# A change to a kernel

A Trainium2 kernel in raw Bass. Each change is traced through the code before it is run; then its result is given, and at the end why.

## The inputs

From the reference program:

~~~python
D_MODEL = 1024
BATCH = 1
SEQ = 512
DEPTH = 1
MEM_LEN = 256
HG_HEADS = 4
HG_KEY_DIM = 128
HG_VAL_DIM = 128
HG_KW = HG_HEADS * HG_KEY_DIM
HG_VW = HG_HEADS * HG_VAL_DIM
HG_CHUNK = 64
ATT_Q_HEADS = 8
ATT_KV_HEADS = 2
ATT_GROUP = ATT_Q_HEADS // ATT_KV_HEADS
ATT_HEAD_DIM = 64
ATT_QW = ATT_Q_HEADS * ATT_HEAD_DIM
ATT_KVW = ATT_KV_HEADS * ATT_HEAD_DIM
WINDOW = 128
ATT_BLOCK = 128
ROPE_THETA = 500000.0
ROT_DIM = ATT_HEAD_DIM // 4
MEM_HEADS = 4
MEM_HEAD_DIM = D_MODEL // MEM_HEADS
D_FF = 2816
CONV_WIDTH = 3
NORM_EPS = 1e-6
IN_SPLITS = (HG_KW, HG_KW, HG_KW, HG_VW, HG_VW, ATT_QW, ATT_KVW, ATT_KVW, D_MODEL, D_MODEL)
IN_COLS = sum(IN_SPLITS)
SPLIT_IDX = [int(c) for c in np.cumsum(IN_SPLITS)[:-1]]
DEPTH_2 = 2
N_EVEN = (DEPTH_2 + 1) // 2
N_ODD = DEPTH_2 // 2
POOL_WINDOWS = (2, 4, 8, 16)
POOL_GROUPS = len(POOL_WINDOWS)
POOL_DIM = D_MODEL // 2
POOL_GROUP_DIM = POOL_DIM // POOL_GROUPS
MLA_HEADS = 8
QK_NOPE_DIM = D_MODEL // 16
Q_BLOCK = 128
def setup_inputs(seed=0):
    out = dict(first_inputs(seed))
    for name, value in second_inputs(seed + 1).items():
        if name != "x":
            out[name + "_2"] = value
    return out
def setup_inputs(seed=0):
    import zlib
    import numpy as np
    out = dict(_drawn_inputs(seed))
    spreads = {}
    factors = {'norm_mix': 3.517,
     'hg_norm': 5.359,
     'attn_sink': 64.0,
     'norm_mem': 8.0,
     'norm_mem_kv': 8.0,
     'norm_ffn': 2.682,
     'conv_b': 7.71,
     'a_q_a_norm_2': 8.0,
     'a_kv_a_norm_2': 5.766,
     'a_q_head_norm_2': 8.0,
     'a_k_head_norm_2': 8.0,
     'ffn2_norm_2': 7.688,
     'a_pool_scale_2': 7.448}
    for name, (base, spread) in spreads.items():
        noise = np.random.default_rng([zlib.crc32(name.encode()), seed]).standard_normal(out[name].shape)
        drawn = base * np.exp(spread * noise) if base else spread * noise
        out[name] = __import__('jax').numpy.asarray(drawn.astype(out[name].dtype))
    for name, factor in factors.items():
        out[name] = (out[name] * factor).astype(out[name].dtype)
    return out
~~~

## The kernel

This version passes the check below. Parts that the changes do not touch are left out, as marked.

~~~python
from contextlib import ExitStack
import numpy as np
import concourse.bass as bass
from concourse import mybir
F32 = mybir.dt.float32
F32R = mybir.dt.float32r
U8 = mybir.dt.uint8
I32 = mybir.dt.int32
ALU = mybir.AluOpType
ACT = mybir.ActivationFunctionType
AX = mybir.AxisListType
P = 128
S = 512
D = 1024
# ... lines 15 to 17 left out
FT = FF // P
# ... lines 19 to 23 left out
MEM_HEADS, MEM_D = 4, 256
MLA_HEADS, MLA_NOPE, MLA_ROPE, MLA_V = 8, 64, 32, 64
MLA_QK = MLA_NOPE + MLA_ROPE
# ... lines 27 to 42 left out
C0, T0 = {}, {}
_c = _t = 0
for _name, _n, _m in PHASES:
    C0[_name], T0[_name] = _c, _t
# ... lines 47 to 53 left out
for _name, _n in [("norm_mix", 8), ("norm_mem", 8), ("norm_mem_kv", 8), ("norm_ffn", 8), ("final_norm", 8),
                  ("ffn1_0", 8), ("ffn1_1", 8), ("mix_0", 8), ("mix_1", 8), ("ffn2_0", 8), ("ffn2_1", 8),
                  ("hg_norm", 4), ("conv_b", 22), ("conv_w0", 22), ("conv_w1", 22), ("conv_w2", 22),
                  ("q_a_norm", 3), ("kv_a_norm", 2), ("q_head", 1), ("k_head", 1), ("k_rope", 1), ("eps_qk", 1), ("pool_scale", 4),
                  ("cc_w0", 8), ("cc_w1", 8), ("cc_w2", 8), ("sink", 8), ("lb0", 8), ("lb1", 8),
                  ("inv_freq", 1), ("rot_sign", 1), ("eps", 1), ("eps_sq", 1), ("both", 8), ("root", 8)]:
    COL[_name] = _at
    _at += _n
NPAR = _at
# ... lines 63 to 69 stand in the diff
def row(tensor, i):
    if isinstance(i, int):
        return tensor[:, i, :]
# ... lines 73 to 77 left out
def free(ap, offset, dims):
    return bass.AP(tensor=ap.tensor, offset=ap.offset + offset, ap=[ap.ap[0]] + dims)
def build(nc, stream, x_in, mem_in, pos_in, par_in, const_in, out):
    ctx = ExitStack()
    with ctx:
        TILE = 4 * S
# ... lines 84 to 88 left out
        def place(name, offset, shape, dt=F32):
            return nc.alloc_sbuf_tensor_at(name, shape, dt, offset=offset)
        H_AT, XH_AT, XL_AT = take(KT * TILE), take(KT * TILE), take(KT * TILE)
        W_AT = [take(4 * CW) for _ in range(6)]
        HID = take(2 * FT * TILE)
        TMP = take(2 * 4 * (S + 8) + 2 * TILE)
# ... lines 95 to 112 left out
        ROPE = take(2 * TILE)
# ... lines 114 to 170 left out
        pm_hi = place("pm_hi", TMP, [P, 2, S], F32R)
        pm_lo = place("pm_lo", TMP + 2 * TILE, [P, 2, S], F32R)
        mo_hi = place("mo_hi", hid(28), [P, KT, S], F32R)
        mo_lo = place("mo_lo", hid(36), [P, KT, S], F32R)
        PAD = 8
        u_p = place("u_p", hid(0), [P, 4, PAD + S])
        lat = place("lat", hid(5), [P, 6, S])
        lat_hi = place("lat_hi", hid(11), [P, 5, S], F32R)
        lat_lo = place("lat_lo", hid(16), [P, 5, S], F32R)
        lat_q2 = place("lat_q2", hid(21), [P, 5, S])
        lat_r = place("lat_r", hid(29), [P, 2, S])
# ... lines 182 to 188 stand in the diff
        causal, twice, sel = pc2[:, 0:P], pc2[:, P:2 * P], pc2[:, 2 * P:2 * P + 224]
        rope = place("rope", ROPE, [P, S])
        ident_r, causal_r = place("ident_r", ROPE + TILE, [P, P], F32R), place("causal_r", ROPE + TILE + 4 * P, [P, P], F32R)
        cat_hi = [place("cat_hi0", hid(36), [P, 4, S], F32R), place("cat_hi1", hid(20), [P, 4, S], F32R)]
        cat_lo = [place("cat_lo0", hid(40), [P, 4, S], F32R), place("cat_lo1", hid(25), [P, 4, S], F32R)]
        q_h = place("q_h", XH_AT, [P, MLA_HEADS, S])
        k_h = place("k_h", XL_AT, [P, MLA_HEADS, S])
        hd_q = [place(f"hd_q{e}", hid(tile), [P, S]) for e, tile in enumerate((34, 35, 8, 9))]
        hd_r, rq = sq, rstd[:, 0:4 * MLA_HEADS]
# ... lines 198 to 207 left out
        ps = nc.alloc_psum_tensor("ps", [P, 8, S], F32)
# ... lines 209 to 211 left out
        hi_ready, lo_ready = sem("hi_ready"), sem("lo_ready")
        chunk_done = sem("chunk_done")
        acc_evac = sem("acc_evac")
# ... lines 215 to 247 left out
        rope2_landed, lat_sq, lat_stat, lat_std, lat_recip, lat_n, lat_hi_ready, lat_ready = (
            sem("rope2_landed"), sem("lat_sq"), sem("lat_stat"), sem("lat_std"), sem("lat_recip"), sem("lat_n"), sem("lat_hi_ready"), sem("lat_ready"))
        u_pad, pool_step, pl_hi_ready, pl_ready, mla_tile, cat0_hi, cat0_ready = (
            sem("u_pad"), sem("pool_step"), sem("pl_hi_ready"), sem("pl_ready"), sem("mla_tile"), sem("cat0_hi"), sem("cat0_ready"))
        mla_const, t5_ready, kr_sum, kr_copied = sem("mla_const"), sem("t5_ready"), sem("kr_sum"), sem("kr_copied")
        hd_sq, hd_stat, hd_std, hd_rstd = sem("hd_sq"), sem("hd_stat"), sem("hd_std"), sem("hd_rstd")
# ... lines 254 to 261 left out
        def pc(name, i, n=1):
            k = COL[name] + i
            return par[:, k:k + n] if isinstance(k, int) else par[:, bass.ds(k, n)]
        def cc(name, n):
            return const_in[:, CCOL[name]:CCOL[name] + n]
        UPS = {f"up{i}": i for i in range(5)}
        FOLLOWED = {
            "mix_out": "norm_mem", "mem_o": "norm_ffn", "down0": "both", "down1": "mix_0",
            "a_out": "ffn2_0", "down2": "ffn1_1", "down3": "mix_1", "c_out": "ffn2_1", "down4": None}
        SCALE = {"mix_out": 1.0, "mem_o": 1.0, "down0": 1.0, "down1": 0.5, "a_out": 1.0, "down2": 0.5, "down3": 0.5,
# ... lines 272 to 279 left out
        def mla_done(engine, i):
            if i in MLA_LAST:
                engine.wait_ge(chunk_done, C0["mla"] + MLA_LAST.index(i) + 1)
            else:
                engine.wait_ge(mla_tile, i + 1 - sum(m < i for m in MLA_LAST))
# ... lines 285 to 290 left out
        WINDOW_BANKS = [[2, 3, 4], [0, 1, 5]]
# ... lines 292 to 315 left out
        def _(sp):
            def load(c, slot):
                src = stream[c] if isinstance(c, int) else stream[bass.ds(c, 1)].rearrange("a p n -> p (a n)")
# ... lines 319 to 337 left out
        def _(act):
            def split_hi(c):
                n, reg = c
                if isinstance(reg, int) and n + reg >= CHUNKS:
                    return
                slot = n % 2
                act.wait_ge(landed[slot], reg * 8 + 16 * (n // 2 + slot))
                if n >= 2:
                    act.wait_ge(chunk_done, reg + (n - 1))
                act.activation(w_hi[slot][:, :], stage[slot][:, :], ACT.Copy).then_inc(hi_ready, 1)
# ... lines 348 to 350 left out
            def residual(name):
                r0, t0, c0 = XR0[name], T0[name], C0[name]
                gain = FOLLOWED[name]
                per = 6 if name.startswith("down") else 2
                def step(it):
                    for pair in range(2):
                        for k in range(per // 2):
                            split_hi((c0 + 2 + pair * (per // 2) + k, it * per))
                        for e in range(2):
                            m = 2 * pair + e
                            if gain:
                                act.wait_ge(acc_evac, it * 4 + t0 + m + 1)
                                act.activation(row(x_hi, it * 4 + m), row(h, it * 4 + m), ACT.Copy,
                                               scale=pc(gain, it * 4 + m)).then_inc(x_hi_ready, 1)
                            if name == "down0":
                                act.wait_ge(both_ss, past(it * 4 + m))
                                act.activation(sq_b[:, e, :], row(h, it * 4 + m), ACT.Square,
                                               scale=pc("root", it * 4 + m)).then_inc(both_sq, 1)
# ... lines 369 to 373 left out
            def up(name):
                c0, t0, f0, conv = C0[name], T0[name], FT * UPS[name], name == "up0"
# ... lines 376 to 483 left out
            def exponentials(v):
                j, p = v // 2, v % 2
                act.wait_ge(wa_max, 2 * v + 2)
                for n in range(BLK):
                    b, c = WINDOW_AT[n]
                    w = len(WINDOW_OF[n]) * P
                    act.activation(w_s[p][:, b, c:c + w], ps[:, WINDOW_BANKS[p][b], c:c + w], ACT.Exp,
                                   bias=small[:, 4 * p + n:4 * p + n + 1], accum_out=small[:, 8 + 4 * p + n:9 + 4 * p + n])
                act.activation(small[:, 16 + 4 * p:20 + 4 * p], small[:, 4 * p:4 * p + 4], ACT.Exp,
                               bias=pc("sink", j + 4 * p)).then_inc(wa_exp, 1)
            def turned(v):
                p = v % 2
                act.wait_ge(wa_turned, v + 1)
                act.activation(w_pT[p][:, 2, :], ps[:, WINDOW_BANKS[p][2], :], ACT.Copy).then_inc(wa_pT_act, 1)
            def out_hi(j):
                act.wait_ge(wa_back, j + 1)
                act.activation(att_hi[:, j, :], ps[:, 7, :], ACT.Copy).then_inc(wa_hi, 1)
# ... lines 501 to 504 left out
            act.activation(va[:, :, :], ps[:, 7, :].rearrange("p (a n) -> p a n", a=BLK), ACT.Copy).then_inc(va_ready, 1)
# ... lines 506 to 514 left out
            def mem_rounded(a, b):
                for k in range(a, b):
                    act.wait_ge(mem_n, k + 1)
                    act.activation(mem_hi[:, k, :], mem_t[:, k % 2, :], ACT.Copy).then_inc(mem_hi_ready, 1)
            c0 = C0["merge"]
            for j in range(4):
                split_hi((c0 + 2 + j, 0))
                for e in range(2):
                    act.wait_ge(mrg_sum, 2 * j + e + 1)
                    act.activation(mrg_hi[:, 2 * j + e, :], gates(j)[1][:, e, :], ACT.Copy).then_inc(mrg_hi_ready, 1)
# ... lines 525 to 528 left out
            act.activation(mem_r, ps[:, 5, 0:MEM], ACT.Sqrt, bias=pc("eps", 0), scale=1.0 / D).then_inc(mem_std, 1)
            mem_rounded(0, KT)
            residual("mix_out")
            def mem_chunks(name, to):
                c0, t0, n0 = C0[name], T0[name], 0 if name == "mem_k" else 4
                def step(it):
                    for j in range(2):
# ... lines 536 to 538 left out
                        act.activation(to(it * 2 + j), ps[:, b:b + 2, 0:MEM], ACT.Copy).then_inc(mem_kv, 1)
# ... lines 540 to 544 left out
            def q_rounded(u):
# ... lines 546 to 548 left out
                act.activation(qm_hi[u % 2][:, :, :], qm[:, :, :], ACT.Copy).then_inc(qm_hi_ready, 1)
            def exponentials(u):
                e = u % 2
                act.wait_ge(ma_max, u * 2 + 2)
                for n in range(BLK):
                    ins = act.activation(m_p[e][:, n, :], ps[:, 4 + n // 2, (n % 2) * MEM:(n % 2 + 1) * MEM], ACT.Exp,
                                         bias=small[:, 4 * e + n:4 * e + n + 1], scale=MEM_D ** -0.5,
# ... lines 556 to 569 left out
            for u in range(MEM_HEADS):
                more = u + 1 < MEM_HEADS
                act.wait_ge(ma_turned, u + 1)
                act.activation(pm_hi[:, :, :], ps[:, 6:8, :], ACT.Copy).then_inc(pm_hi_ready, 1)
# ... lines 574 to 578 left out
                act.activation(mo_hi[:, 2 * u:2 * u + 2, :], ps[:, 6:8, :], ACT.Copy).then_inc(ma_hi, 1)
                if more:
                    divided(u + 1)
                if u + 2 < MEM_HEADS:
                    split_hi((c0 + 4 + u, 0))
# ... lines 584 to 588 left out
            act.activation(both_sum, ps[:, 5, :], ACT.Sqrt, bias=pc("eps_sq", 0), scale=1.0 / D).then_inc(std_ready, 1)
            up("up1")
            stat(NS0["renorm"])
            residual("down1")
# ... lines 593 to 599 stand in the diff
            split_hi((c0 + 3, 0))
            act.wait_ge(rope2_landed, 48)
            act.activation(ident_r[:, :], ident, ACT.Copy).then_inc(mla_const, 1)
            act.activation(causal_r[:, :], causal, ACT.Copy).then_inc(mla_const, 1)
            split_hi((c0 + 4, 0))
            def head_square(i):
                mla_done(act, 8 + i)
                act.wait_ge(hd_stat, 2 + i // 4)
                act.activation(hd_q[i % 4][:, :], ps[:, (t0 + 8 + i) % 4, :], ACT.Square).then_inc(hd_sq, 1)
# ... lines 609 to 612 left out
            act.activation(hd_q[1][:, :], lat[:, 5, :], ACT.Square).then_inc(hd_sq, 1)
            for i in (1, 0):
                act.wait_ge(lat_stat, 2 - i)
# ... lines 616 to 624 stand in the diff
                if i == 3:
                    act.wait_ge(hd_stat, 1)
# ... lines 627 to 644 stand in the diff
            act.wait_ge(hd_stat, 4)
            act.wait_ge(hd_rsplit, 1)
            act.activation(hd_r[:, :], ps[:, 5, :], ACT.Sqrt, bias=pc("eps_qk", 0)).then_inc(hd_std, 1)
            split_hi((c0 + 8, 0))
            def exponentials(v):
                e = v % 2
                act.wait_ge(la_max, 2 * v + 2)
                for n in range(BLK):
                    b, c = CAUSAL_AT[n + 1]
                    w = (n + 1) * P
                    ins = act.activation(l_p[e][:, b, c:c + w], ps[:, 3 * e + b, c:c + w], ACT.Exp, bias=small[:, 4 * e + n:4 * e + n + 1],
                                         scale=rq[:, 8 * n + v:8 * n + v + 1], accum_out=small[:, 8 + 4 * e + n:9 + 4 * e + n])
                ins.then_inc(la_exp, 1)
            def turned(v):
                e = v % 2
                act.wait_ge(la_turned, v + 1)
                act.activation(l_pT[e][:, 1, :], ps[:, 3 * e + 1, :], ACT.Copy).then_inc(la_pT_act, 1)
            def out_hi(pair):
# ... lines 663 to 668 stand in the diff
                    exponentials(v + 1)
                if v >= 3 and v % 2:
                    out_hi(v // 2 - 1)
                if 1 <= v < 5:
                    act.activation(cat_hi[0][:, v - 1, :], u_p[:, v - 1, PAD:PAD + S], ACT.Copy).then_inc(cat0_hi, 1)
                if v == 5:
                    split_hi((c0 + 9, 0))
            out_hi(3)
            residual("a_out")
            stat(NS0["a_out"])
# ... lines 679 to 685 left out
            def conv_mix(it):
                for j in range(2):
                    for k in range(3):
                        split_hi((c0 + 2 + 3 * j + k, it * 6))
                    for e in range(2):
                        act.wait_ge(cz_ready, it * 4 + 2 * j + e + 1)
                        act.activation(row(cc_hi, it * 4 + 2 * j + e), cv[:, e, :], ACT.Copy).then_inc(cc_hi_ready, 1)
# ... lines 693 to 698 left out
        def _(dve):
            for at_start in (rec_ready, mo_ready, mrg_ready, f_ready):
                dve.sem_inc(at_start, 1)
            def split_lo(c):
                n, reg = c
                if isinstance(reg, int) and n + reg >= CHUNKS:
                    return
                slot = n % 2
                dve.wait_ge(hi_ready, reg + (n + 1))
                dve.tensor_tensor(w_lo[slot][:, :], stage[slot][:, :], w_hi[slot][:, :].bitcast(F32),
                                  ALU.subtract).then_inc(lo_ready, 1)
# ... lines 710 to 713 left out
            def residual(name):
                r0, t0, c0, n0 = XR0[name], T0[name], C0[name], N0[name]
                gain, scale = FOLLOWED[name], SCALE[name]
                per = 6 if name.startswith("down") else 2
                def step(it):
                    for pair in range(2):
# ... lines 720 to 724 left out
                        for e in range(2):
# ... lines 726 to 729 left out
                            dve.scalar_tensor_tensor(hm, ps[:, (t0 + m) % 4, :], scale, hm, ALU.mult, ALU.add).then_inc(acc_evac, 1)
                        split_lo((last + 2, it * per))
                        for e in range(2):
                            m = 2 * pair + e
                            if gain:
                                dve.wait_ge(x_hi_ready, it * 4 + (r0 + m + 1))
                                dve.scalar_tensor_tensor(row(x_lo, it * 4 + m), row(h, it * 4 + m), pc(gain, it * 4 + m),
                                                         row(x_hi, it * 4 + m).bitcast(F32), ALU.mult, ALU.subtract).then_inc(x_ready, 1)
# ... lines 738 to 742 left out
            def up(name):
                c0, t0, f0, conv = C0[name], T0[name], FT * UPS[name], name == "up0"
                def step(it):
                    dve.wait_ge(chunk_done, it * 2 + (c0 + 1))
                    for e in range(2):
                        dve.tensor_tensor(gate_b[:, e, 1:1 + S], ps[:, (t0 + e) % 4, :], rstd[:, :], ALU.mult).then_inc(acc_evac, 1)
                    split_lo((c0 + 2, it * 2))
                    dve.wait_ge(f_ready, past(it * 2 + f0))
                    if conv:
                        for e in range(2):
                            f = it * 2 + e
                            g = gate_b[:, e, :]
                            dve.wait_ge(acc_evac, it * 4 + (t0 + e + 1))
                            dve.tensor_scalar(up_b[:, e, :], g[:, 1:1 + S], pc("conv_w1", f), pc("conv_b", f), ALU.mult, ALU.add).then_inc(conv_step, 1)
                            dve.wait_ge(conv_step, it * 6 + 3 * e + 1)
                            dve.scalar_tensor_tensor(up_b[:, e, :], g[:, 0:S], pc("conv_w0", f), up_b[:, e, :], ALU.mult, ALU.add).then_inc(conv_step, 1)
                            dve.wait_ge(conv_step, it * 6 + 3 * e + 2)
                            dve.scalar_tensor_tensor(up_b[:, e, :], g[:, 2:2 + S], pc("conv_w2", f), up_b[:, e, :], ALU.mult, ALU.add).then_inc(conv_step, 1)
                    dve.wait_ge(chunk_done, it * 2 + (c0 + 2))
                    for e in range(2):
                        if conv:
                            dve.wait_ge(silu_ready, it * 2 + (f0 + e + 1))
                        dve.tensor_tensor(up_b[:, e, :], ps[:, (t0 + 2 + e) % 4, :], rstd[:, :], ALU.mult).then_inc(acc_evac, 1)
# ... lines 766 to 802 left out
            c0, t0 = C0["qf"], T0["qf"]
# ... lines 804 to 869 left out
            def ls_heads(it):
# ... lines 871 to 904 left out
                for level in range(9):
                    for e in range(2):
                        a_diag = free(A[e][:, :, :], 0, [[S + P, BLK], [1, P]])
                        bank = 4 + 2 * e + level % 2
# ... lines 909 to 991 left out
            t0 = T0["kv_a"]
# ... lines 993 to 1026 left out
            c0, t0 = C0["merge"], T0["merge"]
# ... lines 1028 to 1054 left out
            def mem_chunks(name, to, hi):
                c0, t0, n0 = C0[name], T0[name], 0 if name == "mem_k" else 4
# ... lines 1057 to 1069 left out
            def q_normed(u):
# ... lines 1071 to 1074 left out
                dve.tensor_tensor(qm[:, :, :], ps[:, b:b + 2, :], free(rstd[:, :], 0, [[0, 2], [1, S]]), ALU.mult).then_inc(acc_evac, 2)
            def q_rest(u):
                dve.wait_ge(acc_evac, t2 + 2 * u + 2)
                dve.wait_ge(qm_hi_ready, u + 1)
                dve.tensor_tensor(qm_lo[u % 2][:, :, :], qm[:, :, :], qm_hi[u % 2][:, :, :].bitcast(F32), ALU.subtract).then_inc(qm_ready, 1)
# ... lines 1080 to 1096 left out
            for u in range(MEM_HEADS):
# ... lines 1098 to 1101 left out
                dve.tensor_tensor(pm_lo[:, :, :], ps[:, 6:8, :], pm_hi[:, :, :].bitcast(F32), ALU.subtract).then_inc(ma_pT, 1)
# ... lines 1103 to 1107 left out
                for d in range(2):
                    dve.tensor_tensor(mo_lo[:, 2 * u + d, :], ps[:, 6 + d, :], mo_hi[:, 2 * u + d, :].bitcast(F32),
                                      ALU.subtract).then_inc(mo_ready, 1)
# ... lines 1111 to 1128 left out
            c0, t0 = C0["a_in"], T0["a_in"]
            def a_in(j, split=True):
                dve.wait_ge(chunk_done, c0 + j + 1)
                for e in range(2):
                    i = 2 * j + e
                    target = lat[:, i, :] if i < 6 else u_p[:, i - 6, PAD:PAD + S]
                    dve.tensor_tensor(target, ps[:, (t0 + i) % 4, :], rstd[:, :], ALU.mult).then_inc(acc_evac, 1)
# ... lines 1136 to 1139 left out
            dve.wait_ge(rope2_landed, 48)
            dve.wait_ge(acc_evac, t0 + 6)
            dve.scalar_tensor_tensor(t5[:, :], lat[:, 5, :], pc("k_rope", 0), rope[:, :], ALU.mult, ALU.mult).then_inc(t5_ready, 1)
# ... lines 1143 to 1146 left out
            def lat_rest(n, i):
                dve.wait_ge(lat_hi_ready, n + 1)
                dve.tensor_tensor(lat_lo[:, i, :], lat[:, i, :], lat_hi[:, i, :].bitcast(F32), ALU.subtract).then_inc(lat_ready, 1)
# ... lines 1150 to 1156 left out
            lat_rest(0, 3)
            lat_rest(1, 4)
            dve.wait_ge(lat_recip, 2)
# ... lines 1160 to 1167 stand in the diff
                    dve.wait_ge(hd_sq, 2 + i)
                elif 8 <= i < 16:
# ... lines 1170 to 1176 stand in the diff
                    ins = dve.tensor_copy(v_mla[:, i - 4, :], src)
                elif i < 16:
                    ins = dve.scalar_tensor_tensor(q_h[:, i - 8, :], src, pc("q_head", 0), rope[:, :], ALU.mult, ALU.mult)
                else:
                    ins = dve.tensor_scalar(u_p[:, i - 16, PAD:PAD + S], src, pc("pool_scale", i - 16), None, ALU.mult)
                ins.then_inc(acc_evac, 1)
# ... lines 1183 to 1213 stand in the diff
                return (small[:, 56 + 4 * e:60 + 4 * e], small[:, 4 * e:4 * e + 4], small[:, 8 + 4 * e:12 + 4 * e],
                        small[:, 24 + 4 * e:28 + 4 * e])
            def maxima(v):
                e = v % 2
                mx, nm, _, _ = cols(e)
                for bank, blocks in enumerate(SCORE_BANKS):
                    dve.wait_ge(la_scores, 3 * v + bank + 1)
# ... lines 1221 to 1224 left out
                if v == 0:
                    dve.wait_ge(hd_rstd, 2)
                dve.wait_ge(la_max, 2 * v + 1)
                dve.scalar_tensor_tensor(nm, mx, -1.0, free(rq, v, [[MLA_HEADS, BLK]]), ALU.mult, ALU.mult).then_inc(la_max, 1)
# ... lines 1229 to 1239 left out
            def out_divided(v):
# ... lines 1241 to 1244 left out
                dve.tensor_tensor(o_t[v // 2 % 2][:, :, half:half + MLA_V], ps[:, 6, :].rearrange("p (a n) -> p a n", a=BLK)[:, :, half:half + MLA_V],
                                  free(rd, 0, [[1, BLK], [0, MLA_V]]), ALU.mult).then_inc(la_ot, 1)
            def out_lo(pair):
                dve.wait_ge(la_hi, pair + 1)
                dve.tensor_tensor(cat_lo[1][:, pair, :], ps[:, 7, :], cat_hi[1][:, pair, :].bitcast(F32), ALU.subtract).then_inc(cat1_ready, 1)
            maxima(0)
            maxima(1)
# ... lines 1252 to 1257 stand in the diff
                if v:
                    out_divided(v - 1)
                if v == 3:
                    split_lo((C0["mla"] + 3, 0))
                if v + 2 < MLA_HEADS:
# ... lines 1263 to 1265 left out
                if v == 6:
                    split_lo((C0["mla"] + 4, 0))
            out_divided(MLA_HEADS - 1)
# ... lines 1269 to 1279 left out
            def conv_taps(it, j):
                for e in range(2):
# ... lines 1282 to 1284 left out
                    dve.tensor_scalar(y, u[:, 2:2 + S], pc("cc_w2", f), None, ALU.mult).then_inc(cv_step, 1)
                    dve.wait_ge(cv_step, it * 12 + (6 * j + 3 * e + 1))
                    dve.scalar_tensor_tensor(y, u[:, 1:1 + S], pc("cc_w1", f), y, ALU.mult, ALU.add).then_inc(cv_step, 1)
                    dve.wait_ge(cv_step, it * 12 + (6 * j + 3 * e + 2))
                    dve.scalar_tensor_tensor(y, u[:, 0:S], pc("cc_w0", f), y, ALU.mult, ALU.add).then_inc(cv_step, 1)
            def conv_mix(it):
                for j in range(2):
# ... lines 1292 to 1299 left out
                    for e in range(2):
                        f = it * 4 + 2 * j + e
                        dve.wait_ge(cc_hi_ready, it * 4 + 2 * j + e + 1)
                        dve.tensor_tensor(row(cc_lo, f), cv[:, e, :], row(cc_hi, f).bitcast(F32), ALU.subtract).then_inc(cc_ready, 1)
# ... lines 1304 to 1309 left out
        def _(pool):
# ... lines 1311 to 1336 left out
            def up(name):
                t0, f0 = T0[name], FT * UPS[name]
                def step(it):
                    for e in range(2):
                        pool.wait_ge(silu_ready, it * 2 + (f0 + e + 1))
                        pool.wait_ge(acc_evac, it * 4 + (t0 + 2 + e + 1))
# ... lines 1343 to 1383 left out
            for m in range(KT):
                pool.tensor_scalar(h[:, m, :], h[:, m, :], pc("final_norm", m), None, ALU.mult).then_inc(renormed, 1)
# ... lines 1386 to 1391 left out
            pool.wait_ge(chunk_done, C0["a_in"])
            pool.memset(u_p[:, :, 0:PAD], 0.0)
# ... lines 1394 to 1399 stand in the diff
                    return u_p[:, g, cut]
                n = slice(g.start, g.stop) if i % 2 else slice(g.start + 3, g.stop + 3)
                return win[:, n, cut]
            for i in range(4):
                if i:
                    pool.wait_ge(pool_step, i)
                g = slice(i, 4)
                pool.tensor_tensor(window(i + 1, g), window(i, g), window(i, g, 1 << i), ALU.add).then_inc(pool_step, 1)
# ... lines 1408 to 1420 stand in the diff
            up("up3")
            sums("down3")
# ... lines 1423 to 1437 left out
        def _(pe):
# ... lines 1439 to 1447 left out
            def begin(c, t, n, reg_c=0, reg_t=0):
                pe.wait_ge(lo_ready, reg_c + (c + 1))
# ... lines 1450 to 1475 left out
            def linear(name, x, ready=None, n=None, before=None, width=S):
                c0, t0 = C0[name], T0[name]
# ... lines 1478 to 1489 left out
            def down(name):
                c0, t0, f0 = C0[name], T0[name], FT * UPS["up" + name[4:]]
                def pair(j, it):
                    t = t0 + 2 * j
                    for i in range(3):
                        c = c0 + 3 * j + i
                        pe.wait_ge(lo_ready, it * 6 + (c + 1))
# ... lines 1497 to 1510 left out
            def first(c):
                for k in range(KT):
                    if c == 0:
                        pe.wait_ge(x_ready, k + 1)
                    if k % 2 == 0:
                        pe.wait_ge(lo_ready if k == 6 else first_lo, c + 1 if k == 6 else 3 * c + k // 2 + 1)
# ... lines 1517 to 1539 left out
            def ls_heads(it):
# ... lines 1541 to 1544 left out
                for level in range(LEVELS):
                    w = 1 << (level - 1) if level else 0
                    for e in range(2):
                        bank = 4 + 2 * e + level % 2
# ... lines 1549 to 1619 left out
            def scores(v):
# ... lines 1621 to 1631 left out
                for b, blocks in enumerate(WINDOW_ORDER):
                    bank = WINDOW_BANKS[p][b]
# ... lines 1634 to 1807 left out
            pe.wait_ge(rope2_landed, 48)
# ... lines 1809 to 1812 left out
            pe.matmul(ps[:, 4, :], sel[:, 0:P], hd_q[1][:, :], start=True, stop=False).then_inc(hd_stat, 1)
            def key_sums():
                pe.wait_ge(hd_sq, 5)
                for g in range(4):
                    mm = pe.matmul(ps[32 * g:32 * g + 32, 4, :], sel[:, P:P + 32], hd_q[KEY_SQUARE[g]][:, :], start=False, stop=True)
                mm.then_inc(hd_stat, 1)
# ... lines 1819 to 1825 stand in the diff
            x_tiles(4, 4, KT)
            c, t = C0["mla"], T0["mla"]
# ... lines 1828 to 1834 stand in the diff
                    for k in range(2):
                        mm = products(ps[:, bank, :], w_at(chunk, k * S + i * P, P), (lat_hi[:, 3 + k, :], lat_lo[:, 3 + k, :]),
                                      k == 0, k == 1)
                elif i < 8:
                    b = i - 4
                    for k in range(2):
                        mm = products(ps[:, bank, :], (lat_hi[:, 3 + k, b * P:(b + 1) * P], lat_lo[:, 3 + k, b * P:(b + 1) * P]),
                                      w_at(chunk, 2 * S + k * S, S), k == 0, k == 1)
                elif i < 16:
                    if i == 8:
                        pe.wait_ge(lat_ready, 5)
                    for k in range(3):
                        mm = products(ps[:, bank, :], w_at(chunk, ((i - 8) % 5) * 3 * P + k * P, P), (lat_hi[:, k, :], lat_lo[:, k, :]),
                                      k == 0, k == 2)
                else:
                    pe.wait_ge(pl_ready, 4)
                    mm = products(ps[:, bank, :], w_at(chunk, 9 * P + (i - 16) * P, P), (pl_hi[:, i - 16, :], pl_lo[:, i - 16, :]), True, True)
                mm.then_inc(chunk_done if i in MLA_LAST else mla_tile, 1)
            def spread(v):
# ... lines 1854 to 1858 left out
                own = free(ident_r[:, :], 32 * (v // 2) + v % 2, [[0, P]])
                out_ap = ps[:, 6 + v % 2, :]
                pe.matmul(out_ap, own, hd_rhi[:, :], start=True, stop=False)
# ... lines 1862 to 1871 stand in the diff
                if i == 5:
# ... lines 1873 to 1882 stand in the diff
                mm = pe.transpose(ps[:, 6, n * P:(n + 1) * P], hd_r[:, n * P:(n + 1) * P], ident)
            mm.then_inc(rq_turned, 1)
            def scores(v):
                e = v % 2
                if v >= 2:
# ... lines 1888 to 1894 stand in the diff
                        w = (n + 1) * P
                        pe.matmul(ps[:, 3 * e + b, at_col:at_col + w], q_h[:, v, n * P:(n + 1) * P], k_h[:, v, 0:w], start=True, stop=False)
                        mm = pe.matmul(ps[:, 3 * e + b, at_col + n * P:at_col + w], ident_r[:, :], causal_r[:, :], start=False, stop=True)
# ... lines 1898 to 1908 left out
            def values(v):
                e = v % 2
                pe.wait_ge(la_pT, v + 1)
# ... lines 1912 to 1917 stand in the diff
                        at = at_col + (n - kb) * P
                        mm = pe.matmul(ps[:, 6, n * P + MLA_V * e:n * P + MLA_V * (e + 1)], l_pT[e][:, b, at:at + P],
# ... lines 1920 to 1928 left out
            def cat(k):
                return cat_hi[k // 4][:, k % 4, :], cat_lo[k // 4][:, k % 4, :]
# ... lines 1931 to 1938 stand in the diff
                    values(v - 1)
                if v == 6:
# ... lines 1941 to 1944 left out
                if v + 2 < MLA_HEADS:
# ... lines 1946 to 1948 left out
            values(MLA_HEADS - 1)
# ... lines 1950 to 1994 left out
def _stream(a):
# ... lines 1996 to 2010 left out
    for layer in range(2):
        out += _up(a["ffn1_w_gate_2"][layer], a["ffn1_w_up_2"][layer]) + _down(a["ffn1_w_down_2"][layer])
        if layer == 0:
            wi = a["a_w_in_2"][0]
            cut = POOL + Q_LORA + KV_LORA
            rope = np.zeros((D, P), np.float32)
# ... lines 2017 to 2033 left out
def _params(a):
    par = np.zeros((P, NPAR), np.float32)
    def put(name, cols):
        par[:cols.shape[0], COL[name]:COL[name] + cols.shape[1]] = cols
# ... lines 2038 to 2066 left out
def _constants():
    c = np.zeros((P, NCONST), np.float32)
    i, j = np.arange(P)[:, None], np.arange(P)[None, :]
    def put(name, a):
        c[:a.shape[0], CCOL[name]:CCOL[name] + a.shape[1]] = a
# ... lines 2072 to 2083 left out
    put("causal", np.where(j <= i, 0.0, NEG))
    put("twice", ((i >= MLA_NOPE) & (j >= MLA_NOPE) & (i % MLA_ROPE == j % MLA_ROPE)).astype(np.float32))
    sel = np.zeros((P, 224))
    for g in range(4):
        sel[MLA_NOPE:MLA_QK, 32 * g:32 * g + 2] = 1.0
    sel[:MLA_NOPE, P] = 1.0
    sel[MLA_NOPE:, P + 1] = 1.0
    sel[:MLA_QK, P + 32] = 1.0
    sel[:MLA_QK, P + 65] = 1.0
    put("sel", sel)
    freq = np.float32(10000.0) ** (-np.arange(0, MLA_ROPE, 2, dtype=np.float32) / np.float32(MLA_ROPE))
# ... lines 2095 to 2103 stand in the diff
    lv = np.arange(7)[None, :, None]
    return (((s >> lv) != (t >> lv)) & ((s >> (lv + 1)) == (t >> (lv + 1)))).astype(np.float32)
def kernel(**inputs):
# ... lines 2107 to 2109 left out
    arrays = {
        "stream": _stream(a),
        "x": np.ascontiguousarray(a["x"][0].T.reshape(KT, P, S).transpose(1, 0, 2)),
        "mem": np.ascontiguousarray(a["mem"][0].T.reshape(KT, P, MEM).transpose(1, 0, 2)),
# ... lines 2114 to 2124 left out
~~~

## The check

Each version is built for the chip and then run in the instruction-level simulator with its race detector on. The run must end, and the outputs must be finite and agree with the reference within bounds. A version can fail by a data race, a semaphore race, a deadlock, NaN or inf, wrong values, a read of memory that it has not written, or a refusal by the build. The simulator fills memory that was never written with NaN and refuses most reads of bytes that still belong to an earlier tile.

## Change 1, to the kernel above

~~~diff
--- before.py
+++ after.py
@@ -63,7 +63,7 @@
 CCOL = {}
 _at = 0
 for _name, _n in [("ident", P), ("ones", P), ("band", 384), ("perm1", P), ("causal", P), ("twice", P), ("sel", 224),
-                  ("rope", S), ("count", 4 * S), ("levels", 7 * P)]:
+                  ("rope", S), ("count", 4 * 16), ("levels", 7 * P)]:
     CCOL[_name] = _at
     _at += _n
 NCONST = _at
@@ -182,7 +182,7 @@
         pl_hi = place("pl_hi", hid(21), [P, 4, S], F32R)
         pl_lo = place("pl_lo", hid(25), [P, 4, S], F32R)
         win = place("win", hid(36), [P, 7, PAD + S])
-        cnt = place("cnt", TMP, [P, 4, S])
+        cnt = place("cnt", TMP, [P, 4, 16])
         v_mla = place("v_mla", hid(29), [P, BLK, MLA_HEADS * MLA_V])
         t5 = place("t5", hid(31), [P, S])
         pc2 = place("pc2", hid(33), [P, 2 * P + 224])
@@ -593,7 +593,7 @@
             act.wait_ge(chunk_done, C0["a_in"])
             act.dma_start(rope[:, :], cc("rope", S)).then_inc(rope2_landed, 16)
             act.dma_start(pc2[:, :], const_in[:, CCOL["causal"]:CCOL["causal"] + 2 * P + 224]).then_inc(rope2_landed, 16)
-            act.dma_start(cnt[:, :, :], cc("count", 4 * S).rearrange("p (a n) -> p a n", a=4)).then_inc(rope2_landed, 16)
+            act.dma_start(cnt[:, :, :], cc("count", 4 * 16).rearrange("p (a n) -> p a n", a=4)).then_inc(rope2_landed, 16)
             stat(NS0["down1"])
             c0, t0 = C0["a_in"], T0["mla"]
             split_hi((c0 + 2, 0))
@@ -616,9 +616,12 @@
                 act.activation(lat_r[:, i, :], ps[:, 5 + i, :], ACT.Sqrt, bias=pc("eps", 0),
                                scale=1.0 / (Q_LORA if i == 0 else KV_LORA)).then_inc(lat_std, 1)
             split_hi((c0 + 5, 0))
-            for n, i in enumerate((3, 4, 0, 1, 2)):
+            def lat_rounded(n, i):
                 act.wait_ge(lat_n, n + 1)
                 act.activation(lat_hi[:, i, :], lat[:, i, :], ACT.Copy).then_inc(lat_hi_ready, 1)
+            lat_rounded(0, 3)
+            lat_rounded(1, 4)
+            split_hi((c0 + 6, 0))
             for i in range(4):
                 mla_done(act, i)
                 src = ps[:, (t0 + i) % 4, :]
@@ -627,18 +630,21 @@
                 act.activation(hd_q[KEY_SQUARE[i]][:, :], src, ACT.Square)
                 act.activation(k_h[0:MLA_NOPE, 2 * i + 1, :], src[MLA_NOPE:2 * MLA_NOPE], ACT.Copy).then_inc(hd_sq, 1)
                 if i == 1:
-                    split_hi((c0 + 6, 0))
+                    for n in range(3):
+                        lat_rounded(2 + n, n)
             act.wait_ge(kr_sum, 1)
-            act.activation(k_h[MLA_NOPE:P, :, :], free(ps[MLA_NOPE:P, 5, :], 0, [[0, MLA_HEADS], [1, S]]), ACT.Copy).then_inc(kr_copied, 1)
-            act.wait_ge(hd_stat, 2)
-            act.activation(hd_r[:, :], ps[:, 4, :], ACT.Sqrt, bias=pc("eps", 0), scale=1.0 / MLA_QK).then_inc(hd_std, 1)
+            for e in range(2):
+                if e:
+                    act.wait_ge(hd_stat, 2)
+                    act.activation(hd_r[:, :], ps[:, 4, :], ACT.Sqrt, bias=pc("eps", 0), scale=1.0 / MLA_QK).then_inc(hd_std, 1)
+                act.activation(k_h[MLA_NOPE:P, 4 * e:4 * e + 4, :], free(ps[MLA_NOPE:P, 5, :], 0, [[0, 4], [1, S]]), ACT.Copy).then_inc(kr_copied, 1)
             split_hi((c0 + 7, 0))
             head_square(0)
             act.wait_ge(hd_rstd, 1)
             act.activation(hd_rhi[:, :], hd_r[:, :], ACT.Copy).then_inc(hd_rhi_ready, 1)
             for i in range(1, 8):
                 head_square(i)
-                if i == 6:
+                if i == 3:
                     for g in range(4):
                         act.wait_ge(pool_step, 8 + g + 1)
                         act.activation(pl_hi[:, g, :], u_p[:, g, PAD:PAD + S], ACT.Copy).then_inc(pl_hi_ready, 1)
@@ -663,6 +669,8 @@
                 act.wait_ge(la_back, pair + 1)
                 act.activation(cat_hi[1][:, pair, :], ps[:, 7, :], ACT.Copy).then_inc(la_hi, 1)
             exponentials(0)
+            mla_done(act, 18)
+            act.activation(u_p[:, 2, PAD:PAD + S], ps[:, 7, :], ACT.Copy, scale=pc("pool_scale", 2)).then_inc(acc_evac, 1)
             for v in range(MLA_HEADS):
                 turned(v)
                 if v + 1 < MLA_HEADS:
@@ -1160,8 +1168,7 @@
             for i in range(3):
                 lat_normed(2 + i, i)
             a_in(4, False)
-            for i in range(3):
-                lat_rest(2 + i, i)
+            split_lo((c0 + 6, 0))
             t0 = T0["mla"]
             def mla_evac(i):
                 if i < 4:
@@ -1170,7 +1177,7 @@
                     dve.wait_ge(hd_sq, i - 2)
                 else:
                     mla_done(dve, i)
-                src = ps[:, (t0 + i) % 4, :]
+                src = ps[:, (t0 + i) % 4 if i < 19 else 6, :]
                 if i < 4:
                     ins = dve.tensor_copy(k_h[0:MLA_NOPE, 2 * i, :], src[0:MLA_NOPE])
                 elif i < 8:
@@ -1183,31 +1190,37 @@
             def key_normed(v):
                 dve.wait_ge(la_spread, v + 1)
                 if v == 0:
-                    dve.wait_ge(kr_copied, 1)
+                    dve.wait_ge(kr_copied, 2)
                 dve.scalar_tensor_tensor(k_h[:, v, :], k_h[:, v, :], pc("k_head", 0), ps[:, 6 + v % 2, :], ALU.mult, ALU.mult).then_inc(la_norm, 1)
             for i in range(7):
                 mla_evac(i)
-                if i == 1:
-                    split_lo((c0 + 6, 0))
+                if i in (1, 2):
+                    for n in range(2 * i - 2, min(2 * i, 3)):
+                        lat_rest(2 + n, n)
             dve.wait_ge(hd_std, 1)
             dve.reciprocal(hd_r[:, :], hd_r[:, :]).then_inc(hd_rstd, 1)
             mla_evac(7)
-            split_lo((C0["mla"] + 2, 0))
-            mla_evac(8)
             dve.wait_ge(hd_rstd, 1)
             dve.wait_ge(hd_rhi_ready, 1)
             dve.tensor_tensor(hd_rlo[:, :], hd_r[:, :], hd_rhi[:, :].bitcast(F32), ALU.subtract).then_inc(hd_rsplit, 1)
+            mla_evac(8)
             mla_evac(9)
+            split_lo((C0["mla"] + 2, 0))
             for i in range(2, 8):
                 mla_evac(8 + i)
                 for v in SPREAD_AT[i]:
                     key_normed(v)
-                if i == 6:
+                if i == 2:
+                    for g in range(4):
+                        dve.wait_ge(pool_step, 4 + g + 1)
+                        u = u_p[:, g, PAD:PAD + S]
+                        dve.scalar_tensor_tensor(u, win[:, g if g % 2 == 0 else g + 3, PAD:PAD + S], 0.5 ** (g + 1), u, ALU.mult, ALU.subtract).then_inc(pool_step, 1)
+                if i == 4:
                     for g in range(4):
                         dve.wait_ge(pl_hi_ready, g + 1)
                         dve.tensor_tensor(pl_lo[:, g, :], u_p[:, g, PAD:PAD + S], pl_hi[:, g, :].bitcast(F32), ALU.subtract).then_inc(pl_ready, 1)
-            for i in range(16, 20):
-                mla_evac(i)
+            mla_evac(16)
+            mla_evac(17)
             dve.wait_ge(rq_turned, 1)
             dve.reciprocal(rq.rearrange("p (n m g) -> p n m g", n=BLK, m=2), free(ps[:, 6, :], 0, [[P, BLK], [1, 2], [32, 4]])).then_inc(hd_rstd, 1)
             def cols(e):
@@ -1252,6 +1265,8 @@
             for v in range(MLA_HEADS):
                 denominators(v)
                 turned(v)
+                if v == 0:
+                    mla_evac(19)
                 if 2 <= v < 6:
                     dve.wait_ge(cat0_hi, v - 1)
                     dve.tensor_tensor(cat_lo[0][:, v - 2, :], u_p[:, v - 2, PAD:PAD + S], cat_hi[0][:, v - 2, :].bitcast(F32), ALU.subtract).then_inc(cat0_ready, 1)
@@ -1394,6 +1409,7 @@
             pool.memset(win[:, :, 0:PAD], 0.0).then_inc(u_pad, 1)
             pool.wait_ge(u_pad, 1)
             pool.wait_ge(acc_evac, T0["a_in"] + 10)
+            pool.wait_ge(lo_ready, C0["mla"] + 2)
             def window(i, g, shift=0):
                 cut = slice(PAD - shift, PAD + S - shift)
                 if i == 0:
@@ -1408,13 +1424,8 @@
             pool.wait_ge(rope2_landed, 48)
             pool.wait_ge(pool_step, 4)
             for g in range(4):
-                b = window(g + 1, slice(g, g + 1))
+                b = window(g + 1, slice(g, g + 1))[:, :, 0:16]
                 pool.tensor_tensor(b, b, cnt[:, g:g + 1, :], ALU.mult).then_inc(pool_step, 1)
-            for g in range(4):
-                b = window(g + 1, slice(g, g + 1))
-                pool.wait_ge(pool_step, 4 + g + 1)
-                u = u_p[:, g:g + 1, PAD:PAD + S]
-                pool.tensor_tensor(u, b, u, ALU.subtract).then_inc(pool_step, 1)
             sums("a_out")
             up("up2")
             sums("down2")
@@ -1819,7 +1830,7 @@
             def query_sums(m):
                 pe.wait_ge(hd_sq, 9 + 4 * m)
                 if m == 0:
-                    pe.wait_ge(kr_copied, 1)
+                    pe.wait_ge(kr_copied, 2)
                 for g in range(4):
                     mm = pe.matmul(ps[32 * g:32 * g + 32, 5, :], sel[:, P + 32 + 32 * m:P + 64 + 32 * m], hd_q[g][:, :], start=(m == 0), stop=(m == 1))
                 mm.then_inc(hd_stat, 1)
@@ -1828,7 +1839,7 @@
             def mla_out(i):
                 chunk = c + sum(i > m for m in MLA_LAST)
                 begin(chunk, t + i, 1)
-                bank = (t + i) % 4
+                bank = (t + i) % 4 if i < 18 else 25 - i
                 if i < 4:
                     if i == 0:
                         pe.wait_ge(lat_ready, 2)
@@ -1862,10 +1873,10 @@
                 pe.matmul(out_ap, own, hd_rlo[:, :], start=False, stop=True).then_inc(la_spread, 1)
             for i in range(2):
                 mla_out(i)
-            for i in range(2, 6):
+            for i in range(2, 7):
                 mla_out(i)
             key_sums()
-            for i in range(6, 9):
+            for i in range(7, 9):
                 mla_out(i)
             for i in range(1, 8):
                 mla_out(8 + i)
@@ -1873,10 +1884,9 @@
                     query_sums(0)
                 for v in SPREAD_AT.get(i, []):
                     spread(v)
-            for i in range(16, 20):
-                mla_out(i)
-                if i == 17:
-                    query_sums(1)
+            mla_out(16)
+            query_sums(1)
+            mla_out(17)
             pe.wait_ge(la_norm, MLA_HEADS)
             pe.wait_ge(hd_std, 2)
             for n in range(BLK):
@@ -1888,7 +1898,7 @@
                     pe.wait_ge(la_pT, v - 1)
                     pe.wait_ge(la_pT_act, v - 1)
                 else:
-                    pe.wait_ge(acc_evac, T0["a_out"] - 1 + e)
+                    pe.wait_ge(acc_evac, T0["a_out"] - 2)
                 for blocks in SCORE_BANKS:
                     for n in blocks:
                         b, at_col = CAUSAL_AT[n + 1]
@@ -1912,6 +1922,8 @@
                 pe.wait_ge(la_pT_act, v + 1)
                 if v:
                     pe.wait_ge(la_ot, v)
+                else:
+                    pe.wait_ge(acc_evac, T0["a_out"])
                 for n in range(BLK):
                     for kb in range(n + 1):
                         b, at_col = CAUSAL_AT[BLK - kb]
@@ -1931,8 +1943,12 @@
             c, t = C0["a_out"], T0["a_out"]
             scores(0)
             scores(1)
+            mla_out(18)
             for v in range(MLA_HEADS):
                 turn(v)
+                if v == 0:
+                    pe.wait_ge(hd_rstd, 2)
+                    mla_out(19)
                 if v >= 3 and v % 2:
                     back(v // 2 - 1)
                 if v:
@@ -2095,9 +2111,9 @@
     ang = np.arange(S, dtype=np.float32)[:, None] * freq[None, :]
     cos, sin = np.cos(ang).T, np.sin(ang).T
     put("rope", np.concatenate([np.ones((MLA_NOPE, S)), cos, cos, -sin, sin]))
-    count = np.stack([1.0 / np.minimum(np.arange(1, S + 1), 2 << g) for g in range(4)])
+    count = np.stack([(2 << g) / np.minimum(np.arange(1, 17), 2 << g) for g in range(4)])
     put("levels", _level_masks().reshape(P, -1))
-    put("count", np.broadcast_to(count.reshape(1, -1), (P, 4 * S)))
+    put("count", np.broadcast_to(count.reshape(1, -1), (P, 4 * 16)))
     return c
 def _level_masks():
     s, t = np.arange(P)[:, None, None], np.arange(P)[None, None, :]
~~~

### Trace

1. The diff, hunk by hunk:
   - `CCOL` "count" and `cnt` shrink from 4×512 to 4×16 columns, and the DMA shrinks with them; `rope2_landed` still reaches 48.
   - ACT: `lat_rounded` is reordered and `split_hi(c0+6)` moves earlier. The `k_h` copy from bank 5 becomes two halves, so `kr_copied` reaches 2. The `pl_hi` copies move to i == 3. ACT now evacuates output 18 from bank 7 into `u_p[:,2]` and increments `acc_evac`.
   - DVE: the `lat_rest` and `split_lo` calls move, and the source bank for 19 is 6. `key_normed` waits for 2. The pool subtraction arrives on DVE at i == 2, on `pool_step`. The `pl_lo` work moves to i == 4, and evacuation 19 moves into the v loop.
   - Pool: gains a wait on `lo_ready`, multiplies only 16 columns, and loses its subtraction block.
   - PE: waits for `kr_copied` 2; outputs 18 and 19 go to banks 7 and 6; `key_sums`, `query_sums` and several waits move.
   - Host: `count` becomes `(2 << g)/min(..)` over 16 positions.

2. Is the shorter correction equal to the old one? For g=0, position 0 carries 2/1, and DVE's factor is `0.5 ** 1`, giving 1. Position 1 gives 2/2·0.5 = 0.5. For g=3, position 0 gives 16·1/16 = 1, position 15 gives 1/16, and later positions are untouched by `cnt` and get 1/16. The largest window is 16, so 16 columns suffice. `b` begins at column PAD, so `[:, :, 0:16]` is the right cut. The values agree.

3. Does DVE read the right `win` rows? Pool uses i = g+1: for g=0 and 2, i is odd and the row is g; for g=1 and 3 it is g+3, so 4 and 6. DVE's `g if g % 2 == 0 else g + 3` gives 0, 4, 2, 6. All are inside the 7 rows. The operands are fp32 in SBUF, legal for VectorE. The indices close.

4. Banks 6 and 7. `25 - i` gives 7 for 18 and 6 for 19. Spreads used both banks, and PE waits `la_norm` 8 before the transposes. Output 18 therefore follows every DVE reader of bank 7. Bank 6 holds the transposes read by `dve.reciprocal(rq...)`, whose increment makes `hd_rstd` 2. PE waits for exactly that before `mla_out(19)`. `values(0)` overwrites bank 6 only after `pe.wait_ge(acc_evac, T0["a_out"])`, which covers 19. This closes.

5. Can `acc_evac` be met by the wrong engine? Outputs 0 to 17 bring it to T−2, with T = `T0["a_out"]`. `scores(0)` waits for T−2 before PE issues 18, so ACT's increment cannot precede DVE's 17th. ACT's 18 and DVE's 19 may finish in either order, but `values(0)` waits for T, which needs both. Banks 0 to 3 are free at T−2; banks 4 and 5 were read before `hd_std` 2, which PE awaited. The scores are covered.

6. `u_p[:,2]` is written by ACT and read by ACT at v == 3. Its `turned(3)` waits for PE's turn(3), which stands after `values(0)` and its wait for T. The Trainium skill's VectorE page warns that same-engine reads need a semaphore; here the chain through PE supplies it. `u_p[:,3]`, read at v == 4, is covered by the same T.

7. `kr_copied`: both halves increment, and both readers wait for 2. The second half follows `hd_stat` 2, from `key_sums`, which depends on `hd_sq` 5 and not on `kr_copied`. No cycle appears.

8. Now the pool chain. Pool's window adds bring `pool_step` to 4, and after `pool.wait_ge(pool_step, 4)` the loop
   `pool.tensor_tensor(b, b, cnt[:, g:g + 1, :], ALU.mult).then_inc(pool_step, 1)`
   adds four more with no wait between them. In the old code the subtractions followed on Pool, after all four multiplications had been issued. The new DVE loop is
   `dve.wait_ge(pool_step, 4 + g + 1)` then `...ALU.subtract).then_inc(pool_step, 1)`.
   Trip g=0: DVE waits for 5, which only Pool's first multiplication can supply. DVE subtracts and increments. Pool may still have only its first multiplication complete, so the value is 6.
   Trip g=1: DVE waits for 6. Is this Pool's second multiplication? Either that one or DVE's own first subtraction supplies it. In the second case DVE reads `win[:,4]` while Pool is still multiplying its first 16 columns.
   Trip g=3: the wait for 8 can be met by 4 window adds plus any 4 of the increments from both engines, for example two from each.

9. Does another line order Pool's four multiplications ahead of DVE's first subtraction? DVE reaches i == 2 after `mla_evac(10)`, which rests on ACT squares and PE outputs. ACT's wait on `pool_step` comes at its i == 3, later, and PE's wait on `pl_ready` later still. Pool's new `pool.wait_ge(lo_ready, C0["mla"] + 2)` orders Pool behind DVE, the opposite direction. `split_lo(C0["mla"] + 2)` waits only on `hi_ready`. The printed lines show no wait on DVE for Pool beyond the quoted one.

10. ACT's `pool_step` waits for 9 to 12 have a related character: 9 could be five Pool-side and DVE-side increments mixed, though DVE's in-order waits narrow that. With Pool at 6 and three subtractions past their own increments, the total 9 appears before Pool has finished.

11. Deadlock on the new order? `mla_out(16)` needs `pl_ready` 4 from DVE i == 4, which needs ACT's `pl_hi` at i == 3, which needs DVE i == 2 and Pool. Pool's `lo_ready` threshold C0[mla]+2 is met by `split_lo(c0 + 6)`, issued before the mla evacuations. The totals reach 12, so the run would end.

12. Weighing: arithmetic, banks and `acc_evac` hold. The fault is `pool_step`, shared by Pool and DVE increments that nothing orders, with DVE's waits for 6, 7 and 8 satisfiable by either. The ambiguous wait comes first, and the data race on `win` is its consequence. Even if Pool happens to finish early, the ordering is unproved, so the detector is expected to report a semaphore race.

Verdict before the run: it fails with a semaphore race (chance of passing: 8 in 100).

### Result

The version failed with a semaphore race.

~~~text
SemaphoreRace: DVE (I-4116) waits for semaphore $215 pool_step >= 6, which can be met by Pool (I-5706) (incremented it to 6) and also by DVE (I-4114) (incremented it to 9): on hardware the wait may pass after either.
~~~

## Trying a fix

Step 8 found this: I-4116 is DVE's trip g=1 wait for `pool_step` 6; Pool I-5706 is its multiplication, DVE I-4114 the trip g=0 subtraction. One wait for 8 before the loop counts Pool's eight increments alone, and repairs trips 2 and 3 too.

~~~diff
--- before.py
+++ after.py
@@ -1212,6 +1212,6 @@
                     key_normed(v)
                 if i == 2:
+                    dve.wait_ge(pool_step, 8)
                     for g in range(4):
-                        dve.wait_ge(pool_step, 4 + g + 1)
                         u = u_p[:, g, PAD:PAD + S]
                         dve.scalar_tensor_tensor(u, win[:, g if g % 2 == 0 else g + 3, PAD:PAD + S], 0.5 ** (g + 1), u, ALU.mult, ALU.subtract).then_inc(pool_step, 1)
~~~

Before DVE adds anything, eight needs all four window adds and all four multiplications. DVE's increments 9 to 12 then follow the wait, so ACT's waits for 9 to 12 each name one subtraction. Totals stay 12 and no memory is added. Pool's multiplications need only `rope2_landed` and a `lo_ready` count that DVE supplies earlier, so no cycle appears. The remaining risk is a fault hidden in the moved evacuations or bank 6 and 7 reuse. Chance of passing: 85 in 100.

The patched version deadlocked.

~~~text
DeadlockException: Deadlock detected!
simulate(): machine quiescent with 28 timeline(s) still parked — deadlock:
  core 0 I-10723: parked on SemWait { wait: SyncWait { sync_type: semaphore, id: 103, ant_name: Some("lo_ready"), wait_mode: sem_ge_imm, wait_value: Some(124), wait_reg: None }, receive_overhead_ns: 12 }
  core 0 I-13731: parked on SemWait { wait: SyncWait { sync_type: semaphore, id: 103, ant_name: Some("lo_ready"), wait_mode: sem_ge_reg, wait_value: None, wait_reg: Some("SP_tmp_190") }, receive_overhead_ns: 0 }
  core 0 I-1536: parked on SemWait { wait: SyncWait { sync_type: semaphore, id: 218, ant_name: Some("mla_tile"), wait_mode: sem_ge_imm, wait_value: Some(17), wait_reg: None }, receive_overhead_ns: 8 }
  core 0 I-1538: parked on DeviceAcquire { device: Engine { engine: Activation, component: WAIT_STAGE }, role: OTHER, parts: DeviceParts { mask: 65535, mode: 0 } }
[cut]
~~~

### A second try, on top of the first

The semaphore race is gone; a deadlock that it hid now shows. The message, cut at its end, has ACT I-1536 waiting for `mla_tile` 17, likely output 18 (19 less two earlier `MLA_LAST` entries), and I-10723, likely PE, waiting for `lo_ready` 124. `mla_out` reads `c` and `t` when called. Change 1 calls it for 18 and 19 after `c, t = C0["a_out"], T0["a_out"]`, so `begin` asks for an `a_out` chunk and for a tile counted from the `a_out` base. DVE's `split_lo` for the next chunks stands at v == 3 and v == 6, behind output 19 at v == 0: a cycle. The repair must give `mla_out` the mla bases at every call; naming them inside it leaves the later uses of `c` and `t` untouched.

~~~diff
--- before.py
+++ after.py
@@ -1838,7 +1838,7 @@
             c, t = C0["mla"], T0["mla"]
             def mla_out(i):
-                chunk = c + sum(i > m for m in MLA_LAST)
-                begin(chunk, t + i, 1)
-                bank = (t + i) % 4 if i < 18 else 25 - i
+                chunk = C0["mla"] + sum(i > m for m in MLA_LAST)
+                begin(chunk, T0["mla"] + i, 1)
+                bank = (T0["mla"] + i) % 4 if i < 18 else 25 - i
                 if i < 4:
                     if i == 0:
~~~

Outputs 18 and 19 now take the last mla chunk, which outputs 16 and 17 already used, so `begin` finds its split counted and `w_at` addresses the right weights. Earlier calls keep their values. ACT's 18 then completes, and DVE's 19 follows turn 0, so `values(0)` can reach its `acc_evac` count. The risk left is that ACT's and DVE's unordered `acc_evac` increments upset a later wait, or that a left-out line conflicts with the moved outputs. Chance of passing: 80 in 100.

The patched version passed the check.

The run confirms both patches together; the first failed alone, the second was not run alone, and no chip ran the patched version. The first cures the race by ordering every subtraction after all four multiplications, which is more order than the early subtractions need; the second cures the deadlock. "need only `rope2_landed`" is false: Pool also waits for `chunk_done`, `u_pad`, `acc_evac` and `pool_step`. The chunk shared with 16 and 17 was a guess: `MLA_LAST` is left out. The splits at v == 3 and v == 6 would not have met the wait either: with two `MLA_LAST` entries below 18, `begin` asked for the third `a_out` chunk, and those two splits reach at most the second.

## Why change 1 failed

In the original kernel every `pool_step` increment was Pool's, on one queue, so a count named one point in its work. The rule, from the code and the first message: an increment that a wait does not count, but that can also meet it in place of a counted one, must be ordered after that wait, or after the increments that it does count. The first fault could also show on a chip: the Trainium skill's architecture page says engines run independently and unsynchronised access is a hazard, so DVE may read uncorrected `win` columns (not run).

The second fault is in plain Python: a nested function reads an outer name at the time of the call. Before the change every `mla_out` call stood ahead of the rebinding of `c` and `t`.

The trace in hindsight. Step 8 decided the first fault, and step 9 rightly finds no other ordering line. Step 10's doubt about 9 to 12 is real, and the wait for 8 removes it.

Step 11 is false in "so the run would end": it adds up `pool_step` but does not test the moved `mla_out` calls, which read rebound names. Steps 4 and 5 take output 18 as correctly issued; step 4's bank numbers for 18 and 19 hold. Step 12 names `pool_step` as the only fault and so leaves out the second. The patched version keeps neither fault.

To carry over. When work moves to another engine but keeps incrementing the same semaphore, check whether each old threshold can now be met by either engine. When a call to a nested Python function moves past a rebinding of names it reads, recompute its indices with the new values.
